# A change to a kernel

A Trainium2 kernel in raw Bass. Each change is traced through the code before it is run; then its result is given, and at the end why.

## The inputs

From the reference program:

~~~python
D_MODEL = 1024
BATCH = 1
SEQ = 512
DEPTH = 1
CHUNK = 64
Q_BLOCK = 128
MEM_TOKENS = 256
D_MIX = D_MODEL
RWKV_HEAD = 64
RWKV_WIDTH = D_MIX // 2
RWKV_HEADS = RWKV_WIDTH // RWKV_HEAD
DECAY_LORA = 64
AAA_LORA = 64
GATE_LORA = 128
RWKV_COLS = 3 * RWKV_WIDTH + DECAY_LORA + AAA_LORA + GATE_LORA
GN_EPS = 64e-5
DIFF_WIDTH = D_MIX - RWKV_WIDTH
DIFF_HEADS = 4
DIFF_VDIM = DIFF_WIDTH // DIFF_HEADS
DIFF_QKDIM = DIFF_VDIM // 2
DIFF_COLS = 3 * DIFF_WIDTH
D_IN_TOTAL = RWKV_COLS + DIFF_COLS
MEM_HEADS = 4
MEM_HEAD_DIM = D_MODEL // MEM_HEADS
D_FF = 4 * D_MODEL
RMS_EPS = 1e-5
NEG_INF = -1e30
DEPTH_2 = 2
HEAD_DIM = 128
EPS = 1e-6
N_HEADS_A = 4
A_WIDTH = N_HEADS_A * HEAD_DIM
IDX_HEADS = 8
IDX_DIM = 64
IDX_TOPK_MAX = 256
N_HEADS_B = 4
GLA_DK = 64
GLA_DV = 128
GLA_GATE_RANK = 16
GLA_TAU = 16.0
B_WIDTH = N_HEADS_B * GLA_DV
N_HEADS_C = 8
C_WIDTH = N_HEADS_C * HEAD_DIM
SB_QBLOCK = 128
ROPE_THETA = 500000.0
ROPE_FRACTION = 4
D_FF_2 = 4 * D_MODEL
def setup_inputs(seed=0):
    out = dict(first_inputs(seed))
    for name, value in second_inputs(seed + 1).items():
        if name != "x":
            out[name + "_2"] = value
    return out
def setup_inputs(seed=0):
    import zlib
    import numpy as np
    out = dict(_drawn_inputs(seed))
    spreads = {}
    factors = {'a0': 2.705,
     'k_k': 2.719,
     'lnx_b': 4.222,
     'norm_mem_w': 6.081,
     'norm_src_w': 4.614,
     'gq_a_2': 8.0,
     'gk_a_2': 8.0,
     'g_gla_2': 6.909,
     'gq_c_2': 8.0,
     'gk_c_2': 8.0}
    for name, (base, spread) in spreads.items():
        noise = np.random.default_rng([zlib.crc32(name.encode()), seed]).standard_normal(out[name].shape)
        drawn = base * np.exp(spread * noise) if base else spread * noise
        out[name] = __import__('jax').numpy.asarray(drawn.astype(out[name].dtype))
    for name, factor in factors.items():
        out[name] = (out[name] * factor).astype(out[name].dtype)
    return out
~~~

## The kernel

This version passes the check below. Parts that the changes do not touch are left out, as marked.

~~~python
from contextlib import ExitStack
import math
import numpy as np
import concourse.bass as bass
from concourse import mybir
F32 = mybir.dt.float32
F32R = mybir.dt.float32r
ACT = mybir.ActivationFunctionType
ALU = mybir.AluOpType
AX = mybir.AxisListType
P = 128
S = 512
KT = 8
TT = S // P
MEM = 256
RING = 4
BODY = 8
DEC = math.exp(-0.5)
NEG = -1.0e30
STREAM = [("rwkv_lora", 2), ("rwkv_k", 4), ("rwkv_r", 4), ("rwkv_v", 4),
          ("diff_q", 4), ("diff_k", 4), ("diff_v", 4), ("mem_k", 8), ("out", 8),
          ("mem_v", 8), ("mem_q", 8), ("mem_o", 8),
# ... lines 23 to 28 left out
UNIT = {}
UNITS = 0
# ... lines 31 to 33 left out
STREAM_UNITS = -(-UNITS // BODY) * BODY
CONSTS = [("ones", 128), ("scalars", 8), ("ident", 128), ("bd_ones", 128), ("rope_a", 128), ("rope_i", 128),
# ... lines 36 to 39 left out
FIRST_CONSTS = 136
CO = {}
N_CONST = 0
# ... lines 43 to 45 left out
VECS = [("norm_mix", 8), ("norm_mem", 8), ("norm_src", 8), ("norm_mlp", 8), ("norm_final", 8),
# ... lines 47 to 50 left out
VO = {}
N_VEC = 0
# ... lines 53 to 56 left out
SC = {"eps1": 0, "eps2": 1, "gn": 2, "kkb": 3, "one": 4}
KK_SCALE = 65536.0
def constants():
    c = np.zeros((P, N_CONST), np.float32)
    def put(name, a):
        o, n = CO[name]
        c[:, o:o + n] = a.reshape(P, n)
# ... lines 64 to 107 left out
    def __init__(self, sems, own):
        self.sems, self.own, self.n, self.latest = sems, own, {}, None
    def inc(self, name=None):
        name = name or self.own
        self.n[name] = self.n.get(name, 0) + 1
        self.latest = (self.sems[name], self.n[name])
        return self.sems[name], 1
def build(nc, x_d, mem_d, w_d, c_d, v_d, out_d, stop=None):
    ctx = ExitStack()
    with ctx:
        def sb(name, shape):
            return ctx.enter_context(nc.sbuf_tensor(name, shape, F32))
        PART = 16
        def sb_both(name, shape):
            offset = nc.sbuf_base
            t = sb(name, shape)
            return t, [nc.alloc_sbuf_tensor_at(f"{name}_r{a}", [P, min(PART, shape[1] - a), S], F32R, offset=offset + a * S * 4)
                       for a in range(0, shape[1], PART)]
        H = sb("H", [P, KT, S])
        HN, (HNR,) = sb_both("HN", [P, KT, S])
        W = sb("W", [P, RING, KT * P])
        WH = ctx.enter_context(nc.sbuf_tensor("WH", [P, 2, KT * P], F32R))
        WL = ctx.enter_context(nc.sbuf_tensor("WL", [P, 2, KT * P], F32R))
        NA = 61
        AR, AR_PARTS = sb_both("AR", [P, NA, S])
        C = sb("C", [P, N_CONST])
        V = sb("V", [P, N_VEC])
        SM = sb("SM", [P, 192])
        PB = [ctx.enter_context(nc.psum_tensor(f"PB{i}", [P, S], F32)) for i in range(8)]
# ... lines 137 to 150 left out
        sems = {n: ctx.enter_context(nc.semaphore(n)) for n in names}
        x_in = [ctx.enter_context(nc.semaphore(f"x_in{i}")) for i in range(KT // 2)]
        slot_loaded = [ctx.enter_context(nc.semaphore(f"slot_loaded{i}")) for i in range(RING)]
        def cst(name, a=0, b=None):
            o, n = CO[name]
            return C[:, o + a:o + (n if b is None else b)]
        def vec(name, a=0, b=None):
            o, n = VO[name]
            return V[:, o + a:o + (n if b is None else b)]
        def sc(name):
            return cst("scalars", SC[name], SC[name] + 1)
        flat = AR[:, :, :].rearrange("p a n -> p (a n)")
        PW = S + 1
        PX = flat[:, 0:14 * PW].rearrange("p (m n) -> p m n", n=PW)
        LORA, GD, K0, R0, V0 = 0, 1, 2, 6, 10
        SIG, CS, AG, KK, BON, GT = (AR[:, a:a + 4, :] for a in (15, 19, 23, 27, 31, 35))
        TMP = AR[:, 39:41, :]
        DQ, DK, DV = (AR[:, a:a + 4, :] for a in (41, 45, 49))
        SQ, ACC, LN, RS = AR[:, 48:56, :], AR[:, 56, :], AR[:, 57, :], AR[:, 58, :]
        PR1, PR2, PT, OSQ, OLN = AR[:, 53:55, :], AR[:, 55:57, :], AR[:, 57:59, :], AR[:, 59, :], AR[:, 60, :]
        def arr(a, b):
            return AR_PARTS[a // PART][:, a % PART:a % PART + b - a, :]
        MAH, MAL, RL = arr(0, 16), arr(16, 32), AR[:, 59:61, :]
        STEPS = {"diff": [(h, t) for h in range(4) for t in range(TT)],
                 "mem": [(h, t) for h in range(4) for t in range(TT)],
                 "A": [(h, t) for t in range(TT) for h in range(4)],
                 "C": [(h, t) for h in range(8) for t in range(TT)]}
        MAPS = {"diff": 2, "mem": 1, "A": 1, "C": 0}
        BASE, EXPB, s0, e0 = {}, {}, 0, 0
        for a in STEPS:
            BASE[a], EXPB[a] = s0, e0
            s0 += len(STEPS[a])
            e0 += len(STEPS[a]) * MAPS[a]
        PIPE = 3
        N_MIX, N_SRC, N_MEM, N_MLP, N_FINAL, N_MIX0, N_FFN0, N_MIX1, N_FFN1 = range(9)
        RES = {N_MEM: 0, N_MLP: 8, N_FINAL: 16, N_FFN0: 24, N_MIX1: 32, N_FFN1: 40, None: 48}
        LAMP, LAME, NLAM, SUBW, KA1 = SM[:, 0:2], SM[:, 2:4], SM[:, 4:5], SM[:, 5:6], SM[:, 6:10]
        ECH = SM[:, 16:48].rearrange("p (a c) -> p a c", c=8)
        def nmax(i, m=0, n=1):
            return SM[:, 48 + 2 * (i % 4) + m:48 + 2 * (i % 4) + m + n]
        def psum_of(i, m=0, n=1):
            return SM[:, 56 + 2 * (i % 4) + m:56 + 2 * (i % 4) + m + n]
        def recip(i, m=0, n=1):
            return SM[:, 64 + 2 * (i % 4) + m:64 + 2 * (i % 4) + m + n]
        def tile(t):
            return slice(t * P, (t + 1) * P)
        def pk(a, n=1, w=None):
            return AR[:, a:a + n, :].rearrange("p a (h n) -> p (a h) n", n=w)
        AQ, BQ = pk(41, 4, 256), pk(45, 4, 256)
        TI, UI, XI = pk(49, 2, 128), pk(51, 2, 128), pk(53, 2, 128)
        TOKA, TOKB, TOKK, TOKV = (pk(a, 1, 128) for a in (55, 56, 57, 58))
        BP, KP = pk(59, 1, 128), pk(60, 1, 128)
        TA, W1, SA, P1 = pk(39, 1, 128), pk(40, 1, 128), pk(18, 1, 128), pk(14 + 7, 1, 128)
        GS = [pk(a, 1, 128) for a in (15, 16, 17)]
        TG = pk(19, 1, 128)
        mview = AR[:, 0:8, :].rearrange("p a (b m) -> p (a b) m", m=MEM)
        MT, MN = mview[:, 0:8, :], mview[:, 8:16, :]
        MK = AR[:, 8:12, :].rearrange("p a (b m) -> p (a b) m", m=MEM)
        MV = AR[:, 19:23, :].rearrange("p (t a) n -> p t (a n)", t=2)
        MNH = arr(40, 44).rearrange("p a (b m) -> p (a b) m", m=MEM)
        MNL = arr(4, 8).rearrange("p a (b m) -> p (a b) m", m=MEM)
        MQ, MO = AR[:, 48:56, :], AR[:, 40:48, :]
        MPR, MPT = AR[:, 32:34, :], AR[:, 34:36, :]
        SPLITS = {"mix": [53, 54, 55, 56, 57, 59, 60, 58], "src": None, "out": range(24, 32), "mem": range(24, 32),
# ... lines 215 to 217 left out
        SPLIT_NO = {name: n for n, name in enumerate(SPLITS)}
        def x_full(x, k):
            return MN[:, k, :] if x == "src" else MO[:, k, :] if x == "mo" else CQ[:, k, :] if x == "oc" else HN[:, k, :]
        def x_hi(x, k):
            return MNH[:, k, :] if x == "src" else arr(SPLITS[x][k], SPLITS[x][k] + 1)[:, 0, :]
        def x_lo(x, k):
            plane = 40 + k if x == "mo" else k if x == "oc" else None
            return MNL[:, k, :] if x == "src" else HNR[:, k, :] if plane is None else arr(plane, plane + 1)[:, 0, :]
        IQ, IK, MISC = AR[:, 0:4, :], AR[:, 4, :], AR[:, 47, :]
        QA, KA, VA = AR[:, 6:10, :], AR[:, 10:14, :], AR[:, 14:18, :]
        GQ, GK, GV, OG = AR[:, 18:20, :], AR[:, 20:22, :], AR[:, 22:26, :], AR[:, 26:30, :]
        SCORE, RLU, T1 = AR[:, 30:34, :], AR[:, 35:37, :], AR[:, 37, :]
        WORK, EQ = AR[:, 35, :], AR[:, 36, :]
        SQA, RA, GB = AR[:, 38:40, :], AR[:, 40:42, :], AR[:, 42:44, :]
        GE = [AR[:, 44:46, :], AR[:, 46:48, :]]
        GQE, GKE, ATT = AR[:, 48:50, :], AR[:, 50:52, :], AR[:, 52:56, :]
        GEB, GED = AR[:, 0:2, :], AR[:, 2:4, :]
        GKT = AR[:, 38:40, :].rearrange("p a (t n) -> p (a t) n", n=256)
        GSH = AR[:, 40:42, :].rearrange("p a (t n) -> p (a t) n", n=256)
        GSQ = AR[:, 44:48, :]
        APR, APT = AR[:, 35:37, :], AR[:, 38:40, :]
        IW = SM[:, 80:112].rearrange("p (t h) -> p t h", h=8)
        TOP = SM[:, 112:120]
        NGT = SM[:, 120:121]
        GQS, GCS = SM[:, 121:122], SM[:, 122:123]
        VT = {"diff": 0, "mem": 4, "ab": 12, "c": 20}
        EV2 = 50
        EV3 = EV2 + 30
        LEVELS = [None, 1, 2, 4, 8, 16, 32, 64]
        LEVEL_AT = {11 + 2 * l: l for l in range(8)}
        INDEX_STEPS = [(t, h) for t in range(1, TT) for h in range(8)]
        def rope_plane(j):
            return IQ[:, j, :] if j < 4 else IK if j == 4 else QA[:, j - 5, :] if j < 9 else KA[:, j - 9, :]
        CQ, CK, CV = AR[:, 0:8, :], AR[:, 8:16, :], AR[:, 16:24, :]
        CL, CN, CPR = (AR[:, a:a + 4, :] for a in (24, 28, 32))
        CR, CSQ, CRS = (AR[:, a:a + 2, :] for a in (36, 38, 40))
        CPT = AR[:, 42:46, :]
        C_ROUNDS = range(-4, 19)
        def PT_of(name):
            return {"diff": PT, "mem": MPT, "A": APT}[name]
# ... lines 258 to 277 left out
            def split_unit(i, j):
                pool.wait_ge(slot_loaded[j % RING], 16 * (BODY // RING * i + (j // RING + 1)))
                if not isinstance(i, int) or j >= 2:
                    pool.wait_ge(sems["w_used"], BODY * i + (j - 1))
                w = W[:, j % RING, :]
                pool.tensor_tensor(WH[:, j % 2, :], w, ones, ALU.mult).then_inc(sems["w_round"], 1)
                pool.wait_ge(sems["w_round"], BODY * i + (j + 1))
                pool.tensor_tensor(WL[:, j % 2, :], w, WH[:, j % 2, :].bitcast(F32), ALU.subtract)\
                    .then_inc(sems["w_split"], 1)
# ... lines 287 to 294 left out
        def _(act):
            A = Count(sems, "act_step")
            ends = [0]
            def end_stage():
                ends[0] += 1
                act.drain().then_inc(sems["stage"], 1)
                act.wait_ge(sems["stage"], 3 * ends[0])
            def f(out, in_, func, **k):
                return act.activation(out, in_, func, **k)
            def rstd(n, eps, w=S):
                act.wait_ge(sems["norm_ms"], n + 1)
                f(LN[:, 0:w], PB[4][:, 0:w], ACT.Ln, scale=1.0 / 1024, bias=sc(eps)).then_inc(*A.inc())
                act.wait_ge(*A.latest)
                f(RS[:, 0:w], LN[:, 0:w], ACT.Exp, scale=-0.5).then_inc(*A.inc("norm_rs"))
            def round_x(x, norm=None):
                for k in range(KT):
                    if norm is not None:
                        act.wait_ge(sems["norm_out"], norm * KT + k + 1)
                    f(x_hi(x, k), x_full(x, k), ACT.Copy).then_inc(*A.inc("x_hi"))
            def used(name, i):
                act.wait_ge(sems["w_used"], UNIT[name] + i + 1)
# ... lines 316 to 327 left out
            for m in range(14):
                used("rwkv_lora", m)
                f(PX[:, m, 1:PW], PB[m % 4][:, :], ACT.Copy).then_inc(*A.inc("ev_act"))
                if m == 5:
                    act.wait_ge(sems["lora_in"], 2)
# ... lines 333 to 340 left out
            for p in range(4):
                act.wait_ge(sems["prep_mm"], 8 + p + 1)
                f(GT[:, p, :], PB[4 + p][:, :], ACT.Copy).then_inc(*A.inc("prep_act"))
            for m in range(4):
                used("diff_q", m)
                f(DQ[:, m, :], PB[(14 + m) % 4][:, :], ACT.Copy, scale=0.125).then_inc(*A.inc("ev_act"))
            for p in range(4):
                act.wait_ge(sems["kkln_in"], p + 1)
                f(CS[:, p, :], CS[:, p, :], ACT.Ln).then_inc(*A.inc())
            act.wait_ge(*A.latest)
            for p in range(4):
                f(CS[:, p, :], CS[:, p, :], ACT.Exp, scale=-0.5, bias=sc("kkb")).then_inc(*A.inc("kk_rs"))
            for m in range(4):
                used("diff_k", m)
                f(DK[:, m, :], PB[(18 + m) % 4][:, :], ACT.Copy).then_inc(*A.inc("ev_act"))
            for p in range(4):
                act.wait_ge(sems["cs_ready"], p + 1)
                f(SIG[:, p, :], SIG[:, p, :], ACT.Exp, scale=-DEC).then_inc(*A.inc("exp_ready"))
                if p >= 2:
                    act.wait_ge(sems["exp_used"], p - 1)
                f(TMP[:, p % 2, :], CS[:, p, :], ACT.Exp, scale=DEC).then_inc(*A.inc("exp_ready"))
                f(CS[:, p, :], CS[:, p, :], ACT.Exp, scale=-DEC).then_inc(*A.inc("exp_ready"))
            for m in range(5):
                if m < 4:
                    used("diff_v", m)
                    f(DV[:, m, :], PB[(22 + m) % 4][:, :], ACT.Copy).then_inc(*A.inc("vt_ev"))
                if m:
                    act.wait_ge(sems["vt_tr"], VT["diff"] + m)
                    f(DV[:, m - 1, :], PB[4 + (m - 1) % 2][:, :], ACT.Copy).then_inc(*A.inc("ev_act"))
            def tr_evac(name, j, n, bank=0):
                b = BASE[name]
                act.wait_ge(sems["tr_mm"], b + j + 1)
                if j >= 2:
                    act.wait_ge(sems["pv_mm"], b + j - 1)
                f(PT_of(name)[:, j % 2, 0:n * P], PB[bank][:, 0:n * P], ACT.Copy).then_inc(*A.inc("tr_ev"))
            steps = STEPS["diff"]
            for i in range(len(steps) + PIPE + 2):
                if i < len(steps):
                    w = (steps[i][1] + 1) * P
                    act.wait_ge(sems["sc_max"], i + 1)
                    if i >= 2:
                        act.wait_ge(sems["tr_mm"], i - 1)
                    f(PR1[:, i % 2, 0:w], PB[4 + 2 * (i % 2)][:, 0:w], ACT.Exp, bias=nmax(i, 0), accum_out=psum_of(i, 0))\
                        .then_inc(*A.inc("sc_exp"))
                    f(PR2[:, i % 2, 0:w], PB[5 + 2 * (i % 2)][:, 0:w], ACT.Exp, bias=nmax(i, 1), accum_out=psum_of(i, 1))\
                        .then_inc(*A.inc("sc_exp"))
                if 2 <= i < len(steps) + 2:
                    tr_evac("diff", i - 2, steps[i - 2][1] + 1)
                j = i - PIPE
                if 0 <= j < len(steps) and steps[j][1] == TT - 1:
                    h = steps[j][0]
                    act.wait_ge(sems["pv_mm"], j + 1)
                    if h:
                        act.wait_ge(sems["on_mm"], h)
                    f(OSQ, PB[2 + h % 2][:, :], ACT.Square).then_inc(*A.inc("on_sq"))
                j = i - PIPE - 1
                if 0 <= j < len(steps) and steps[j][1] == TT - 1:
                    h = steps[j][0]
                    act.wait_ge(sems["on_mm"], h + 1)
                    if h:
                        act.wait_ge(sems["on_out"], h)
                    f(OLN, PB[1][:, :], ACT.Ln, scale=1.0 / P, bias=sc("eps1")).then_inc(*A.inc())
                    act.wait_ge(*A.latest)
                    f(OLN, OLN, ACT.Exp, scale=-0.5).then_inc(*A.inc("on_rs"))
            end_stage()
            for t in range(TT):
                for n, dst in enumerate((TOKA, TOKV, TOKB, TOKK)):
                    act.wait_ge(sems["ch_tr"], 4 * t + n + 1)
                    f(dst, PB[4 + n][:, :].rearrange("p (a n) -> p a n", n=P), ACT.Copy).then_inc(*A.inc("ch_trev"))
                act.wait_ge(sems["w1_mm"], 3 * t + 1)
                f(P1, PB[7][:, :].rearrange("p (a n) -> p a n", n=P), ACT.Copy).then_inc(*A.inc("w1_ev"))
                act.wait_ge(sems["w1_mm"], 3 * t + 2)
                f(TA, PB[5][:, :].rearrange("p (a n) -> p a n", n=P), ACT.Copy).then_inc(*A.inc("w1_ev"))
                act.wait_ge(sems["w1_mm"], 3 * t + 3)
                f(W1, PB[6][:, :].rearrange("p (a n) -> p a n", n=P), ACT.Copy, scale=-1.0).then_inc(*A.inc("w1_ev"))
                act.wait_ge(sems["y_mm"], t + 1)
                f(HN[:, 0:4, tile(t)], PB[7][:, :].rearrange("p (a n) -> p a n", n=P), ACT.Copy).then_inc(*A.inc("y_ev"))
                end_stage()
            act.dma_start(MT, mem_d).then_inc(sems["mem_in"], 16)
# ... lines 420 to 437 left out
            for m in range(8):
                used("mem_k", m)
                f(MK[:, m, :], PB[m % 4][:, 0:MEM], ACT.Copy).then_inc(*A.inc("ev_act"))
            act.preload_act_table_set("natural_log")
            for k in range(KT):
# ... lines 443 to 446 left out
            for m in range(9):
                if m < 8:
                    used("mem_v", m)
                    f(MV[:, :, tile(m)], PB[m % 4][:, 0:MEM].rearrange("p (t n) -> p t n", t=2), ACT.Copy).then_inc(*A.inc("vt_ev"))
                if m:
                    act.wait_ge(sems["vt_tr"], VT["mem"] + m)
                    f(MV[:, :, tile(m - 1)], PB[5 + (m - 1) % 2][:, 0:MEM].rearrange("p (t n) -> p t n", t=2), ACT.Copy)\
                        .then_inc(*A.inc("ev_act"))
            def mem_query(m):
                used("mem_q", m)
                f(MQ[:, m, :], PB[6 + m % 2][:, :], ACT.Copy, scale=1.0 / 16).then_inc(*A.inc("ev_act"))
            mem_query(0)
            mem_query(1)
# ... lines 460 to 486 left out
            def mlp(n, nxt, eps):
                for half in range(2):
                    done = 32 * n + 16 * half
                    up = UNIT[f"up{n}{'ab'[half]}"]
                    def hidden_tile(i, j):
                        act.wait_ge(sems["w_used"], i * 4 + (up + j + 1))
                        if not isinstance(i, int) or j >= 2:
                            act.wait_ge(sems["mlp_a"], i * 4 + (done + j - 1))
                        act.activation(RL[:, j % 2, :], PB[j][:, :], ACT.Relu).then_inc(sems["relu"], 1)
                        act.wait_ge(sems["relu"], i * 4 + (done + j + 1))
                        act.activation(RL[:, j % 2, :], RL[:, j % 2, :], ACT.Square).then_inc(sems["hid_sq"], 1)
                        act.wait_ge(sems["hid_sq"], i * 4 + (done + j + 1))
                        hi = MAH[:, i * 4 + j, :] if isinstance(i, int) else MAH[:, bass.ds(i * 4 + j, 1), :].rearrange("p a n -> p (a n)")
                        act.activation(hi, RL[:, j % 2, :], ACT.Copy).then_inc(sems["hid_hi"], 1)
                    for j in range(4):
                        hidden_tile(0, j)
# ... lines 503 to 521 left out
            round_x("ab", N_MIX0)
            def ev2(i, out, scale=1.0, func=ACT.Copy):
                act.wait_ge(sems["w_used"], UNIT["i_q"] + i + 1)
                f(out, PB[i % 2][:, :], func, scale=scale).then_inc(*A.inc("ev_act"))
            def head_rstd(j, bank, out, done, nm, nr):
                act.wait_ge(sems[nm], j + 1)
                if j >= 2:
                    act.wait_ge(sems[done], j - 1)
                f(out, PB[bank][:, :], ACT.Ln, scale=1.0 / P, bias=sc("eps2")).then_inc(*A.inc())
                act.wait_ge(*A.latest)
                f(out, out, ACT.Exp, scale=-0.5).then_inc(*A.inc(nr))
            for i in range(30):
# ... lines 534 to 538 left out
                if 19 <= i < 27:
                    last_v = VA[:, i - 19, :] if i < 23 else GV[:, i - 23, :]
                    act.wait_ge(sems["vt_tr"], VT["ab"] + i - 18)
                    f(last_v, PB[2][:, :], ACT.Copy).then_inc(*A.inc("ev_act"))
                if 18 <= i < 26:
                    act.wait_ge(sems["w_used"], UNIT["i_q"] + i + 1)
                    f(dst, PB[i % 2][:, :], ACT.Copy).then_inc(*A.inc("vt_ev"))
                elif i < 26:
                    ev2(i, dst, s_)
# ... lines 548 to 564 left out
                if 10 <= i < 18:
                    j = i - 10
                    if j >= 2:
                        act.wait_ge(sems["a_mm"], j - 1)
                    act.wait_ge(sems["ev_act"], EV2 + i + 1)
                    f(SQA[:, j % 2, :], dst, ACT.Square).then_inc(*A.inc("a_sq"))
                if 11 <= i < 19:
# ... lines 572 to 599 left out
            for i in range(len(steps) + PIPE):
# ... lines 601 to 609 left out
                if i >= PIPE:
                    h, t = steps[i - PIPE]
                    act.wait_ge(sems["pv_mm"], b + i - PIPE + 1)
                    f(HN[:, h, tile(t)], PB[3 + (i - PIPE) % 2][:, 0:P], ACT.Copy).then_inc(*A.inc("o_ev"))
            act.wait_ge(*A.latest)
            act.wait_ge(sems["gla_out"], 4)
# ... lines 616 to 627 left out
            def c_transposed(j):
                w = (steps[j][1] + 1) * P
                act.wait_ge(sems["tr_mm"], b + j + 1)
                if j >= 4:
                    act.wait_ge(sems["pv_mm"], b + j - 3)
                f(CPT[:, j % 4, 0:w], PB[0][:, 0:w], ACT.Copy).then_inc(*A.inc("tr_ev"))
            def c_rms(c, hd):
                act.wait_ge(sems["c_nm"], 2 * hd + c + 1)
                if hd:
                    act.wait_ge(sems["c_sc"], 2 * hd + c - 1)
                f(CRS[:, c, :], PB[7][:, :], ACT.Ln, scale=1.0 / P, bias=sc("eps2")).then_inc(*A.inc("c_rln"))
            for r in C_ROUNDS:
# ... lines 640 to 667 left out
                if r % 2 == 0 and 0 <= hd - 1 < 8:
                    act.wait_ge(sems["vt_tr"], VT["c"] + hd)
                    f(CV[:, hd - 1, :], PB[7][:, :], ACT.Copy).then_inc(*A.inc("ev_act"))
                if r % 2 == 0 and hd < 8:
                    for c, x in enumerate((CQ, CK)):
                        act.wait_ge(sems["w_used"], UNIT["c_in"] + 3 * hd + c + 1)
                        f(x[:, hd, :], PB[2 + c][:, :], ACT.Copy).then_inc(*A.inc("ev_act"))
                        act.wait_ge(*A.latest)
                        if hd:
                            act.wait_ge(sems["c_nm"], 2 * hd + c - 1)
                        f(CSQ[:, c, :], x[:, hd, :], ACT.Square).then_inc(*A.inc("c_sq"))
                if r % 2 and hd < 8:
                    c_rms(0, hd)
                    act.wait_ge(sems["w_used"], UNIT["c_in"] + 3 * hd + 3)
                    f(CV[:, hd, :], PB[2][:, :], ACT.Copy).then_inc(*A.inc("vt_ev"))
                    c_rms(1, hd)
                if r >= 3:
                    h, t = steps[2 * r - 6]
                    act.wait_ge(sems["pv_mm"], b + 2 * r - 4)
                    f(CQ[:, h, t * P:(t + 2) * P], PB[1][:, 0:2 * P], ACT.Copy).then_inc(*A.inc("o_ev"))
            act.wait_ge(*A.latest)
            round_x("oc")
# ... lines 690 to 698 left out
        def _(dve):
            D = Count(sems, "dve_step")
            ends = [0]
            def end_stage():
                ends[0] += 1
                dve.drain().then_inc(sems["stage"], 1)
                dve.wait_ge(sems["stage"], 3 * ends[0])
            def tt(out, a, b, op):
                return dve.tensor_tensor(out, a, b, op)
            def stt(out, a, scalar, b, op0, op1):
                return dve.scalar_tensor_tensor(out, a, scalar, b, op0, op1)
            def ts(out, a, s1, s2, op0, op1=None):
                if op1 is None:
                    return dve.tensor_scalar(out, a, s1, None, op0)
                return dve.tensor_scalar(out, a, s1, s2, op0, op1)
            def add_squares(n, k, w=S):
                dve.wait_ge(sems["norm_sq"], n * KT + k + 1)
                if k:
                    dve.wait_ge(*D.latest)
                    tt(ACC[:, 0:w], SQ[:, 0, 0:w] if k == 1 else ACC[:, 0:w], SQ[:, k, 0:w], ALU.add)\
                        .then_inc(*D.inc("norm_acc" if k == KT - 1 else None))
            def rest(x, k):
                dve.wait_ge(sems["x_hi"], SPLIT_NO[x] * KT + k + 1)
                tt(x_lo(x, k), x_full(x, k), x_hi(x, k).bitcast(F32), ALU.subtract).then_inc(*D.inc("x_lo"))
            def scale_out(n, src, w, width=S, x=None):
                dve.wait_ge(sems["norm_rs"], n + 1)
                for k in range(KT):
                    stt(x_full(x, k) if x else src(k), src(k), vec(w, k, k + 1), RS[:, 0:width], ALU.mult, ALU.mult)\
                        .then_inc(*D.inc("norm_out"))
                if x:
                    for k in range(KT):
                        rest(x, k)
            def residual(n, unit, bank, per=1):
                for k in range(KT):
                    dve.wait_ge(sems["w_used"], UNIT[unit] + per * (k + 1))
                    tt(H[:, k, :], H[:, k, :], PB[bank(k)][:, :], ALU.add).then_inc(*D.inc("norm_h"))
                    if k:
                        add_squares(n, k - 1)
                add_squares(n, KT - 1)
            def rd(out, in_, op, negate=False):
                return dve.tensor_reduce(out, in_, AX.X, op, negate=negate)
            def mlp(n):
# ... lines 741 to 767 left out
            def shift(m, name=None):
                dve.wait_ge(sems["ev_act"], m + 1)
                cur = PX[:, m, 1:PW]
                tt(TMP[:, m % 2, :], PX[:, m, 0:S], cur, ALU.subtract).then_inc(*D.inc())
                dve.wait_ge(*D.latest)
                stt(cur, TMP[:, m % 2, :], vec("mu", m, m + 1), cur, ALU.mult, ALU.add).then_inc(*D.inc(name))
# ... lines 774 to 818 left out
            for i in range(len(steps) + PIPE + 2):
# ... lines 820 to 829 left out
                if 0 <= j < len(steps):
# ... lines 831 to 835 left out
                    dve.wait_ge(*D.latest)
                    ts(PR2[:, j % 2, 0:w], PR2[:, j % 2, 0:w], recip(j, 1), None, ALU.mult).then_inc(*D.inc())
                    dve.wait_ge(*D.latest)
                    stt(PR1[:, j % 2, 0:w], PR1[:, j % 2, 0:w], recip(j, 0), PR2[:, j % 2, 0:w], ALU.mult, ALU.add)\
                        .then_inc(*D.inc("prob"))
                j = i - PIPE - 1
                if 0 <= j < len(steps) and steps[j][1] == TT - 1:
                    h = steps[j][0]
                    dve.wait_ge(sems["on_rs"], h + 1)
                    stt(HN[:, 4 + h, :], PB[2 + h % 2][:, :], SUBW, OLN, ALU.mult, ALU.mult).then_inc(*D.inc("on_out"))
            end_stage()
            for g in GS:
                dve.memset(g, 0.0).then_inc(*D.inc())
            dve.wait_ge(*D.latest)
            def two(bank):
                return PB[bank][:, :].rearrange("p (a n) -> p a n", n=256)
            def four(bank):
                return PB[bank][:, :].rearrange("p (a n) -> p a n", n=P)
            def heads4(x, q):
                return x[:, q::2, :]
# ... lines 856 to 864 left out
                def masked(n, count, bank):
                    dve.wait_ge(sems["ch_aq"], 10 * t + count)
                    h = 4 * (n % 4 // 2) + n % 2
                    tt((AQ if n < 4 else BQ)[:, h:h + 3:2, :], two(bank), masks, ALU.mult).then_inc(*D.inc("ch_aqev"))
# ... lines 869 to 928 left out
            for i in range(len(steps) + 1):
                if i < len(steps):
                    dve.wait_ge(sems["sc_mm"], BASE["mem"] + i + 1)
                    rd(nmax(i), PB[4 + i % 2][:, 0:MEM], ALU.max, negate=True).then_inc(*D.inc("sc_max"))
                if i:
                    j = i - 1
# ... lines 935 to 952 left out
            def rope(j):
                kind = "i" if j < 5 else "a"
                x = rope_plane(j)
                dve.wait_ge(sems["rope_mm"], j + 1)
                tt(T1, PB[3][:, :], cst("sin_" + kind), ALU.mult).then_inc(*D.inc())
                tt(x, x, cst("cos_" + kind), ALU.mult).then_inc(*D.inc())
                dve.wait_ge(*D.latest)
                tt(x, x, T1, ALU.add).then_inc(*D.inc("rope_ev"))
# ... lines 961 to 976 left out
            def rel(l, dst):
                s = LEVELS[l]
                g = GB.rearrange("p a (g n) -> p (a g) n", n=2 * s)
                tt(dst.rearrange("p a (g n) -> p (a g) n", n=2 * s), g, g[:, :, s - 1:s].to_broadcast([P, 1024 // (2 * s), 2 * s]),
                   ALU.subtract).then_inc(*D.inc("lv_d"))
# ... lines 982 to 1001 left out
            def a_scale(j):
                x = rope_plane(5 + j)
                dve.wait_ge(sems["a_rs"], j + 1)
                stt(x, x, GQS if j < 4 else vec("gk_a"), RA[:, j % 2, :], ALU.mult, ALU.mult).then_inc(*D.inc("a_sc"))
            def topk_round(t, n):
                w = (t + 1) * P
                src = SCORE[:, t, 0:w] if n == 0 else WORK[:, 0:w]
                dve.wait_ge(*D.latest)
                dve.max(TOP, src).then_inc(*D.inc())
                dve.wait_ge(*D.latest)
                if n < 15:
                    dve.match_replace(WORK[:, 0:w], TOP, src, -3.0e38).then_inc(*D.inc())
                else:
                    topk_end(t)
# ... lines 1016 to 1083 left out
            for i in range(len(steps) + 1):
                if i < len(steps):
# ... lines 1086 to 1093 left out
                    dve.wait_ge(*D.latest)
                    rd(nmax(i), pb[:, 0:w], ALU.max, negate=True).then_inc(*D.inc("sc_max"))
                if i:
                    j = i - 1
# ... lines 1098 to 1112 left out
            def c_scale(c, h):
                x = (CQ, CK)[c][:, h, :]
                dve.wait_ge(sems["c_rs"], 2 * h + c + 1)
                stt(x, x, (GCS, vec("gk_c"))[c], CRS[:, c, :], ALU.mult, ALU.mult).then_inc(*D.inc("c_sc"))
# ... lines 1117 to 1149 left out
        def _(pe):
            T = Count(sems, None)
# ... lines 1152 to 1154 left out
            def end_stage():
                ends[0] += 1
                pe.drain().then_inc(sems["stage"], 1)
                pe.wait_ge(sems["stage"], 3 * ends[0])
                for b in range(8):
                    free[b] = None
            def take(b):
                if free[b] is not None:
                    pe.wait_ge(sems[free[b][0]], free[b][1])
                    free[b] = None
            def mm(out, lhsT, rhs, start=True, stop=True, **k):
                return pe.matmul(out, lhsT, rhs, start=start, stop=stop, **k)
            def tr(out, in_):
                return pe.transpose(out, in_, cst("ident"))
            def weights(u, j):
                pe.wait_ge(sems["w_split"], u + 1)
                return lambda k: (WH[:, j % 2, tile(k)], WL[:, j % 2, tile(k)])
            def first_pair(banks, x, u, width=S):
                def part(n, wi, xi, start=False, stop=False):
                    for k in range(KT):
                        if n == 0 and wi == 0:
                            pe.wait_ge(sems[("x_hi", "x_lo")[xi]], SPLIT_NO[x] * KT + k + 1)
                        ins = pe.matmul(PB[banks[n]][:, 0:width], (WH, WL)[wi][:, (u + n) % 2, tile(k)],
                                        (x_hi, x_lo)[xi](x, k)[:, 0:width], start=start and k == 0, stop=stop and k == KT - 1)
                    return ins
# ... lines 1180 to 1185 left out
                part(1, 1, 0, start=True)
                part(0, 0, 1, stop=True).then_inc(sems["w_used"], 1)
                part(1, 0, 0)
                part(1, 0, 1, stop=True).then_inc(sems["w_used"], 1)
            def product(out, lhs, rhs, start=True, stop=True):
                for k in range(KT):
                    (lh, ll), (rh, rl) = lhs(k), rhs(k)
                    pe.matmul(out, lh, rl, start=start and k == 0, stop=False)
                    pe.matmul(out, ll, rh, start=False, stop=False)
                for k in range(KT):
                    ins = pe.matmul(out, lhs(k)[0], rhs(k)[0], start=False, stop=stop and k == KT - 1)
                return ins
            def planes_of(x, a=0, b=S):
                return lambda k: (x_hi(x, k)[:, a:b], x_lo(x, k)[:, a:b])
            def project(n, bank0, ev, x, first=True, width=S, banks=4, evbase=0):
                for m in range(n):
                    u = unit[0]
                    b = (bank0 + m) % banks
                    if first and m == 0:
                        first_pair((b, (b + 1) % banks), x, u, width)
                    elif not first or m > 1:
                        take(b)
                        product(PB[b][:, 0:width], weights(u, u), planes_of(x, 0, width)).then_inc(*T.inc("w_used"))
                    unit[0] += 1
                    free[b] = (ev, evbase + m + 1)
            def to_tokens(bank, src, n, ev, tiles=TT):
                pe.wait_ge(sems["vt_ev"], n + 1)
                take(bank)
                for t in range(tiles):
                    last = tr(PB[bank][:, tile(t)], src(t))
                last.then_inc(*T.inc("vt_tr"))
                free[bank] = ("ev_act", ev)
            def norm_sum(n, width=S):
                pe.wait_ge(sems["norm_acc"], n + 1)
                mm(PB[4][:, 0:width], cst("ones"), ACC[:, 0:width]).then_inc(*T.inc("norm_ms"))
                free[4] = ("norm_rs", n + 1)
# ... lines 1222 to 1226 left out
            def prep(n, lhsT, rhs, w=S):
                b = 4 + n % 4
                take(b)
                mm(PB[b][:, :], lhsT, rhs).then_inc(*T.inc("prep_mm"))
                free[b] = ("prep_act", n + 1) if n < 12 else ("kkln_in", n - 11) if n < 16 else ("prep_dve", n - 15)
            project(14, 0, "ev_act", "mix")
            pe.wait_ge(sems["sig_ready"], 1)
            for p in range(4):
                prep(p, vec("dec_aaa_up", p * P, (p + 1) * P)[0:64], PX[0:64, LORA, 1:PW])
            for p in range(4):
                prep(4 + p, vec("dec_aaa_up", p * P, (p + 1) * P)[64:128], PX[64:128, LORA, 1:PW])
            for p in range(4):
                prep(8 + p, vec("g_up", p * P, (p + 1) * P), PX[:, GD, 1:PW])
            project(4, 14, "ev_act", "mix", first=False, evbase=14)
            pe.wait_ge(sems["c_rest"], 16)
            for p in range(4):
                pe.wait_ge(sems["kk_sq"], p + 1)
                prep(12 + p, cst("bd_ones"), CS[:, p, :])
            project(4, 18, "ev_act", "mix", first=False, evbase=18)
            for p in range(4):
                pe.wait_ge(sems["bonus_in"], p + 1)
                prep(16 + p, cst("bd_ones"), BON[:, p, :])
            for m in range(5):
                if m < 4:
                    project(1, 22 + m, "vt_ev", "mix", first=False, evbase=VT["diff"] + m)
                if m:
                    to_tokens(4 + (m - 1) % 2, lambda t: DV[:, m - 1, tile(t)], VT["diff"] + m - 1, 22 + m)
            steps = STEPS["diff"]
            for i in range(len(steps) + PIPE + 1):
                j = i - PIPE - 1
                if 0 <= j < len(steps) and steps[j][1] == TT - 1:
                    h = steps[j][0]
                    pe.wait_ge(sems["on_sq"], h + 1)
                    take(1)
                    mm(PB[1][:, :], cst("ones"), OSQ).then_inc(*T.inc("on_mm"))
                    free[1] = ("on_rs", h + 1)
                if i < len(steps):
                    h, t = steps[i]
                    w = (t + 1) * P
                    if i == 0:
                        pe.wait_ge(sems["ev_act"], 26)
                    for m in range(2):
                        b = 4 + 2 * (i % 2) + m
                        take(b)
                        r = slice(64 * m, 64 * m + 64)
                        last = mm(PB[b][:, 0:w], DQ[r, h, tile(t)], DK[r, h, 0:w])
                        if m:
                            last.then_inc(*T.inc("sc_mm"))
                        free[b] = ("sc_exp", 2 * (i + 1))
                if 2 <= i < len(steps) + 2:
                    j = i - 2
                    pe.wait_ge(sems["prob"], j + 1)
                    take(0)
                    for k in range(steps[j][1] + 1):
                        last = tr(PB[0][:, tile(k)], PR1[:, j % 2, tile(k)])
                        if k == steps[j][1]:
                            last.then_inc(*T.inc("tr_mm"))
                    free[0] = ("tr_ev", j + 1)
                j = i - PIPE
                if 0 <= j < len(steps):
                    h, t = steps[j]
                    pe.wait_ge(sems["tr_ev"], j + 1)
                    b = 2 + h % 2
                    if t == 0:
                        take(b)
                    for k in range(t + 1):
                        last = mm(PB[b][:, tile(t)], DV[:, h, tile(k)], PT[:, j % 2, tile(k)], start=k == 0, stop=k == t)
                        if k == t:
                            last.then_inc(*T.inc("pv_mm"))
                    if t == TT - 1:
                        free[b] = ("on_out", h + 1)
            end_stage()
            def bank4(b, p):
                return PB[b][:, p * P:(p + 1) * P]
            alpha, beta = (lambda p, t: KK[:, p, tile(t)]), (lambda p, t: AG[:, p, tile(t)])
            def px(m, t, lo=0, n=P):
                return PX[:, m, 1 + t * P + lo:1 + t * P + lo + n]
            for t in range(TT):
                for n, src in enumerate((alpha, lambda p, t: px(V0 + p, t), lambda p, t: BP[:, p, :], lambda p, t: KP[:, p, :])):
                    if n >= 2:
                        pe.wait_ge(sems["ch_in"], 2 * t + n - 1)
                    for p in range(4):
                        last = tr(bank4(4 + n, p), src(p, t))
                        if p == 3:
                            last.then_inc(*T.inc("ch_tr"))
                def head_products(n, bank):
                    for e in range(2):
                        h = 4 * (n % 4 // 2) + n % 2 + 2 * e
                        p, r = h // 2, slice(64 * (h % 2), 64 * (h % 2) + 64)
                        lhsT = (beta(p, t) if n < 4 else px(K0 + p, t))[r]
                        o = 256 * e
                        mm(PB[bank][:, o:o + P], lhsT, alpha(p, t)[r])
                        last = mm(PB[bank][:, o + P:o + 256], lhsT, px(R0 + p, t)[r])
                        if e:
                            last.then_inc(*T.inc("ch_aq"))
# ... lines 1322 to 1429 left out
            for i in range(len(steps) + PIPE):
                if i < len(steps):
                    h, t = steps[i]
                    b = 4 + i % 2
                    take(b)
                    pe.wait_ge(sems["ev_act"], evb + 16 + 2 * h + 2)
                    for j in range(2):
                        last = mm(PB[b][:, 0:MEM], MQ[:, 2 * h + j, tile(t)], MK[:, 2 * h + j, :], start=j == 0, stop=j == 1)
# ... lines 1438 to 1474 left out
                    def up_unit(i, j):
                        if half == 0 and isinstance(i, int) and j < 2:
                            if done and j == 0:
                                pe.wait_ge(sems["relu"], done)
                            if j == 0:
                                first_pair((0, 1), x, up)
                            return
                        w = weights(i * 4 + (up + j), j)
                        if done or not isinstance(i, int):
                            pe.wait_ge(sems["relu"], i * 4 + (done + j - 3))
                        product(PB[j][:, :], w, planes_of(x)).then_inc(sems["w_used"], 1)
# ... lines 1486 to 1518 left out
            def rope_mm(j):
                if j < 5:
                    pe.wait_ge(sems["ev_act"], EV2 + j + 1)
                else:
                    pe.wait_ge(sems["a_sc"], j - 4)
                take(3)
                mm(PB[3][:, :], cst("rope_i" if j < 5 else "rope_a"), rope_plane(j)).then_inc(*T.inc("rope_mm"))
                free[3] = ("rope_ev", j + 1)
            for i in range(30):
# ... lines 1528 to 1533 left out
                if i == 7:
                    pe.wait_ge(sems["ev_act"], EV2 + 6)
                    for t in range(TT):
                        last = tr(PB[2][:, tile(t)], MISC[:, tile(t)])
# ... lines 1538 to 1590 left out
                if i == 27:
                    pe.wait_ge(sems["ev_act"], EV2 + 26)
                    for t in range(3):
                        if t == 0 or t == 2:
# ... lines 1595 to 1662 left out
            def c_transpose(j):
                pe.wait_ge(sems["c_prob"], j + 1)
                take(0)
                for k in range(steps[j][1] + 1):
                    last = tr(PB[0][:, tile(k)], CPR[:, j % 4, tile(k)])
                    if k == steps[j][1]:
                        last.then_inc(*T.inc("tr_mm"))
                free[0] = ("tr_ev", b0 + j + 1)
            def c_norm(c, hd):
                pe.wait_ge(sems["c_sq"], 2 * hd + c + 1)
                take(7)
                mm(PB[7][:, :], cst("ones"), CSQ[:, c, :]).then_inc(*T.inc("c_nm"))
                free[7] = ("c_rln", 2 * hd + c + 1)
            for r in C_ROUNDS:
# ... lines 1677 to 1690 left out
                for j in (2 * r - 6, 2 * r - 5):
                    if j >= 0:
                        h, t = steps[j]
                        pe.wait_ge(sems["tr_ev"], b0 + j + 1)
                        pe.wait_ge(sems["ev_act"], EV3 + 3 * h + 3)
                        if j >= 2 and j % 2 == 0:
                            pe.wait_ge(sems["o_ev"], 32 + j // 2)
# ... lines 1698 to 1719 left out
def planes(a):
    a = np.ascontiguousarray(np.asarray(a).T)
    return np.ascontiguousarray(a.reshape(a.shape[0] // P, P, a.shape[1]).transpose(1, 0, 2))
def units(w):
    k, n = w.shape
    a = w.reshape(k // (KT * P), KT, P, n // P, P).transpose(3, 0, 2, 1, 4)
    return a.reshape(-1, P, KT * P)
# ... lines 1727 to 1758 left out
    def put(name, a):
        o, n = VO[name]
        v[:, o:o + n] = a.reshape(n, P).T
# ... lines 1762 to 1786 left out
def kernel(**inputs):
# ... lines 1788 to 1793 left out
    aps = [nc.dram_tensor(n, a.shape, F32, kind="ExternalInput").ap() for n, a in arrays.items()]
    out = nc.dram_tensor("h_out", (P, KT, S), F32, kind="ExternalOutput").ap()
# ... lines 1796 to 1800 left out
~~~

## The check

Each version is built for the chip and then run in the instruction-level simulator with its race detector on. The run must end, and the outputs must be finite and agree with the reference within bounds. A version can fail by a data race, a semaphore race, a deadlock, NaN or inf, wrong values, a read of memory that it has not written, or a refusal by the build. The simulator fills memory that was never written with NaN and refuses most reads of bytes that still belong to an earlier tile.

## Change 1, to the kernel above

~~~diff
--- before.py
+++ after.py
@@ -167,7 +167,8 @@
         TMP = AR[:, 39:41, :]
         DQ, DK, DV = (AR[:, a:a + 4, :] for a in (41, 45, 49))
         SQ, ACC, LN, RS = AR[:, 48:56, :], AR[:, 56, :], AR[:, 57, :], AR[:, 58, :]
-        PR1, PR2, PT, OSQ, OLN = AR[:, 53:55, :], AR[:, 55:57, :], AR[:, 57:59, :], AR[:, 59, :], AR[:, 60, :]
+        PR1, PR2, PT, OSQ, OLN = AR[:, 15:17, :], AR[:, 17:19, :], AR[:, 19:21, :], AR[:, 21, :], AR[:, 22, :]
+        DIFF_V_AT = {1: 1, 5: 2, 9: 3}
         def arr(a, b):
             return AR_PARTS[a // PART][:, a % PART:a % PART + b - a, :]
         MAH, MAL, RL = arr(0, 16), arr(16, 32), AR[:, 59:61, :]
@@ -360,13 +361,15 @@
                     act.wait_ge(sems["exp_used"], p - 1)
                 f(TMP[:, p % 2, :], CS[:, p, :], ACT.Exp, scale=DEC).then_inc(*A.inc("exp_ready"))
                 f(CS[:, p, :], CS[:, p, :], ACT.Exp, scale=-DEC).then_inc(*A.inc("exp_ready"))
-            for m in range(5):
-                if m < 4:
+            def diff_values(m, tokens):
+                if not tokens:
                     used("diff_v", m)
-                    f(DV[:, m, :], PB[(22 + m) % 4][:, :], ACT.Copy).then_inc(*A.inc("vt_ev"))
-                if m:
-                    act.wait_ge(sems["vt_tr"], VT["diff"] + m)
-                    f(DV[:, m - 1, :], PB[4 + (m - 1) % 2][:, :], ACT.Copy).then_inc(*A.inc("ev_act"))
+                    f(DV[:, m, :], PB[1][:, :], ACT.Copy).then_inc(*A.inc("vt_ev"))
+                else:
+                    act.wait_ge(sems["vt_tr"], VT["diff"] + m + 1)
+                    f(DV[:, m, :], PB[1][:, :], ACT.Copy).then_inc(*A.inc("ev_act"))
+            diff_values(0, False)
+            diff_values(0, True)
             def tr_evac(name, j, n, bank=0):
                 b = BASE[name]
                 act.wait_ge(sems["tr_mm"], b + j + 1)
@@ -384,8 +387,12 @@
                         .then_inc(*A.inc("sc_exp"))
                     f(PR2[:, i % 2, 0:w], PB[5 + 2 * (i % 2)][:, 0:w], ACT.Exp, bias=nmax(i, 1), accum_out=psum_of(i, 1))\
                         .then_inc(*A.inc("sc_exp"))
+                if i - 1 in DIFF_V_AT:
+                    diff_values(DIFF_V_AT[i - 1], True)
                 if 2 <= i < len(steps) + 2:
                     tr_evac("diff", i - 2, steps[i - 2][1] + 1)
+                if i in DIFF_V_AT:
+                    diff_values(DIFF_V_AT[i], False)
                 j = i - PIPE
                 if 0 <= j < len(steps) and steps[j][1] == TT - 1:
                     h = steps[j][0]
@@ -1246,11 +1253,8 @@
             for p in range(4):
                 pe.wait_ge(sems["bonus_in"], p + 1)
                 prep(16 + p, cst("bd_ones"), BON[:, p, :])
-            for m in range(5):
-                if m < 4:
-                    project(1, 22 + m, "vt_ev", "mix", first=False, evbase=VT["diff"] + m)
-                if m:
-                    to_tokens(4 + (m - 1) % 2, lambda t: DV[:, m - 1, tile(t)], VT["diff"] + m - 1, 22 + m)
+            project(1, 1, "vt_ev", "mix", first=False, evbase=VT["diff"])
+            to_tokens(1, lambda t: DV[:, 0, tile(t)], VT["diff"], 23)
             steps = STEPS["diff"]
             for i in range(len(steps) + PIPE + 1):
                 j = i - PIPE - 1
@@ -1264,7 +1268,11 @@
                     h, t = steps[i]
                     w = (t + 1) * P
                     if i == 0:
-                        pe.wait_ge(sems["ev_act"], 26)
+                        pe.wait_ge(sems["ev_act"], 22)
+                if i - 1 in DIFF_V_AT:
+                    m = DIFF_V_AT[i - 1]
+                    to_tokens(1, lambda t: DV[:, m, tile(t)], VT["diff"] + m, 23 + m)
+                if i < len(steps):
                     for m in range(2):
                         b = 4 + 2 * (i % 2) + m
                         take(b)
@@ -1289,12 +1297,15 @@
                     b = 2 + h % 2
                     if t == 0:
                         take(b)
+                        pe.wait_ge(sems["ev_act"], 23 + h)
                     for k in range(t + 1):
                         last = mm(PB[b][:, tile(t)], DV[:, h, tile(k)], PT[:, j % 2, tile(k)], start=k == 0, stop=k == t)
                         if k == t:
                             last.then_inc(*T.inc("pv_mm"))
                     if t == TT - 1:
                         free[b] = ("on_out", h + 1)
+                if i in DIFF_V_AT:
+                    project(1, 1, "vt_ev", "mix", first=False, evbase=VT["diff"] + DIFF_V_AT[i])
             end_stage()
             def bank4(b, p):
                 return PB[b][:, p * P:(p + 1) * P]
~~~

### Trace

1. Hunks in order.
 - Planes: `PR1, PR2, PT, OSQ, OLN` move from 53..60 to 15:17, 17:19, 19:21, 21 and 22 of `AR`; new dict `DIFF_V_AT = {1: 1, 5: 2, 9: 3}`.
 - ScalarE: the five-trip V loop becomes `diff_values(m, tokens)`, called for m=0 before the attention loop. It reads `PB[1]`, writes `DV[:, m, :]` and raises `vt_ev` or `ev_act`.
 - ScalarE attention loop: token copy at i-1 in the dict, first copy at i in the dict.
 - TensorE: only V head 0 is projected and transposed up front, in bank 1.
 - TensorE score step: the wait drops from `ev_act` 26 to 22; `to_tokens(1, ...)` is added at i = 2, 6, 10.
 - TensorE PV step: new wait `ev_act >= 23 + h` at t == 0; new `project(1, 1, ...)` at the end of i = 1, 5, 9, reading split "mix".

2. Do the `ev_act` counts fit? `rwkv_*` gives 14, `diff_q` 4, `diff_k` 4, so 22 before any V. Token copies make 23, 24, 25, 26 for m = 0..3. `to_tokens` stores `23 + m`, and the PV wait `23 + h` equals head h's own copy. The first score needs only Q and K, which is 22. All agree.

3. Bank 1 handover. `diff_k` m=3 lands in (18+3)%4 = 1 with `free[1] = ("ev_act", 22)`. The first `project` takes that and sets `vt_ev` 1; `to_tokens` waits `vt_ev` 1 and sets `ev_act` 23. At i=1 the project takes 23; at i=2 the transposes take `vt_ev` 2 and set 24. At i=5 and 6 the values are 24, then `vt_ev` 3 and 25. At i=7 `on_mm` for head 0 takes 25 and sets `("on_rs", 1)`. At i=9 the project takes `on_rs` 1; at i=10 the transposes set 26; at i=11 `on_mm` for head 1 takes 26. ScalarE's read of bank 1 for `OLN` at i=7 precedes `on_rs` 1, so every reuse is covered by a `take`.

4. Can this cycle? TensorE at i=2 waits `vt_ev` 2, which ScalarE raises at the end of its i=1. ScalarE's i=1 needs `sc_max` 2, from scores TensorE issued at i=1 before the project. ScalarE's i=2 needs `sc_max` 3 before `diff_values(1, True)`; TensorE issues score 2 right after the transposes, and those do not need that copy. `act.wait_ge(sems["tr_mm"], i - 1)` at i=2 asks for tr_mm 1, produced at TensorE i=2. At i=10 the same pattern holds: `vt_ev` 4 comes from ScalarE i=9, which needs `w_used` of the project at the end of TensorE i=9. That project takes `on_rs` 1, made at ScalarE i=7. PV for heads 1, 2, 3 starts at i = 7, 11, 15, after copies at i = 2, 6, 10. No cycle in the printed waits. The weight stream order also stays diff_v 0..3 and then `mem_k`.

5. Moved planes against `SIG` (15..18) and `CS` (19..22). ScalarE's last writes there are the Exp instructions, earlier on its own queue. The later readers are VectorE's, in lines left out. The first `PR1` write waits `sc_max` 1, raised by VectorE; the Trainium skill's PSUM page calls VectorE's queue strict FIFO, so earlier VectorE reads finish first if they stand before the loop, which the left-out lines decide. The chunk stage reuses 15..17 as `GS`, zeroed after `end_stage`, 18 as `SA`, 19 as `TG` and 21 as `P1`, so nothing printed there needs the old decay planes. Writers precede readers under the new names: Exp writes `PR1`/`PR2`, `tr_evac` writes `PT`, Square writes `OSQ`, Ln writes `OLN`.

6. What do the late projections read? `product(..., planes_of(x, 0, width))` uses `x_hi("mix", k)`, planes 53, 54, 55, 56, 57, 59, 60, 58, and `x_lo("mix", k)`. The hi planes are the ones the attention buffers have just vacated; `DV` ends at 52, so they survive. For "mix", `x_lo` has `plane = None`, hence `HNR[:, k, :]`. `HNR` is the alias from `HN, (HNR,) = sb_both("HN", ...)`: the low halves live in HN's own bytes, planes 0 to 7.

7. Does anything write `HN` inside the attention loop? Yes, VectorE: `stt(HN[:, 4 + h, :], PB[2 + h % 2][:, :], SUBW, OLN, ...)` with `j = i - PIPE - 1`. Head 0 has its last tile at j=3, so i=7, writing `HN[:, 4, :]`. Head 1 has j=7, so i=11. In the old code all four V projections finished before the attention loop, so this write fell on dead low halves.

8. Compare with each project. m=1 at TensorE i=1 and m=2 at i=5 precede the i=7 `on_mm`. The VectorE write waits `on_rs` 1, which follows `on_mm` 1, and TensorE's matmuls complete in program order; those two reads are safe. m=3 is at the end of TensorE i=9, after the head-0 `on_out`.

9. Is that write ordered before the m=3 read, or only racing with it? At TensorE i=9, before the project, PV with j=6 waits `tr_ev >= 7`. ScalarE raises tr_ev 7 in `tr_evac("diff", 6, ...)` at its i=8, after the Exp of i=8, which waits `sc_max` 9. VectorE raises that in its iteration 8 (the reduce itself is left out, though the mem loop's form and the count of one per step fix it). The `on_out` stands at the end of iteration 7 on the same FIFO queue. So the write lands before the read along a semaphore chain: not a race, and the same on every schedule.

10. Effect. For m=3 and k=4, `pe.matmul(out, lh, rl, ...)` multiplies the weights' high part by head 0's normalised attention output rather than by the residual left after rounding to float32r. The true low part is a small rounding remainder; the substitute is an RMS-normalised vector times `SUBW`, of ordinary size. An eighth of the contraction gets a spurious term comparable to the signal. `DV[:, 3, :]` is then wrong and finite, PV for head 3 carries it, and `HN[:, 7, :]` feeds the output projection.

11. Remaining places. The lambda's `m` is consumed inside `to_tokens` before the score loop rebinds it. Score banks 4..7 no longer host V transposes; their `free` entries come from `prep` as `prep_dve` and are taken at i = 0 and 1. An F32 write later read through an F32R alias might meet a builder check; the Trainium skill does not say so, and none is printed.

12. Weighing. Semaphore counts, bank 1 reuse and progress close. The certain fault is the overwritten low plane 4, read by the fourth V projection after an ordered write. The expectation is a run that ends with finite outputs that miss the reference. A race report is less likely because of the chain in step 9.

Verdict before the run: it gives wrong values (chance of passing: 4 in 100).

### Result

The version read memory that it had not written, or went out of bounds.

~~~text
RuntimeError: Attempt to read data for sbuf tensor HN_r0_49 (id: 8) accessed memory that's potentially conflicting with
  - HN (line 119, 
~~~

## Why change 1 failed

Another version passed the same check. Against the failing version:

~~~diff
--- before.py
+++ after.py
@@ -168,7 +168,7 @@
         DQ, DK, DV = (AR[:, a:a + 4, :] for a in (41, 45, 49))
         SQ, ACC, LN, RS = AR[:, 48:56, :], AR[:, 56, :], AR[:, 57, :], AR[:, 58, :]
         PR1, PR2, PT, OSQ, OLN = AR[:, 15:17, :], AR[:, 17:19, :], AR[:, 19:21, :], AR[:, 21, :], AR[:, 22, :]
-        DIFF_V_AT = {1: 1, 5: 2, 9: 3}
+        DIFF_V_AT = {1: 1, 3: 2, 5: 3}
         def arr(a, b):
             return AR_PARTS[a // PART][:, a % PART:a % PART + b - a, :]
         MAH, MAL, RL = arr(0, 16), arr(16, 32), AR[:, 59:61, :]
~~~

The late V projection reads bytes that were last written under another name. `sb_both` lays `HN` and `HN_r0` over the same bytes. For split "mix", `x_lo` returns `HNR[:, k, :]`, the rounding remainders that `rest` wrote through that alias.

In the attention loop VectorE writes `HN[:, 4 + h, :]` with `j = i - PIPE - 1`, so head 0 (j = 3) lands in `HN[:, 4, :]` at i = 7. With `DIFF_V_AT = {1: 1, 5: 2, 9: 3}` head 3's V is projected at i = 9, and its k = 4 product takes `HNR[:, 4, :]`. Those bytes now belong to `HN`, so the simulator refuses the read. The message names `HN_r0` and `HN`, not the instructions; in the printed code this is the only pair that fits, and the version that passes changes only when the V projections of heads 2 and 3 are issued. The deciding rule is the check's own: it refuses most reads of bytes that still belong to an earlier tile, and this one is among them.

`{1: 1, 3: 2, 5: 3}` puts the last projection at i = 5, ahead of TensorE's `on_mm` at i = 7, which the VectorE write waits for through `on_rs`. That is a cure: the remainders are read while they exist. By the code a chip would be harmed too, multiplying attention output as a low half and giving wrong, finite V for head 3 (not run).

The trace in hindsight. Steps 6 to 10 reach the real cause: the alias, the i = 7 write, the i = 9 read and the semaphore chain between them recount correctly. The way of failing was wrong.

Step 11 set the decisive point aside: "An F32 write later read through an F32R alias might meet a builder check; the Trainium skill does not say so, and none is printed." It considered only a builder check. The check's text, printed above the change, says that the simulator "refuses most reads of bytes that still belong to an earlier tile", and `alloc_sbuf_tensor_at` makes `HN` and `HN_r0` two separate tensors over those bytes. Most reads through one of bytes last written through the other stop the run before any output can be compared, and this one is among them, so step 12's "a run that ends with finite outputs" does not follow.

Step 5 left the old decay planes open; the passing version keeps the buffers in planes 15 to 22 and passes.

To carry over. When a change delays a read past other work, list every write to those bytes under every alias up to the new place of the read. If the last write went through a different tensor name, expect this simulator, which refuses most such reads, to stop the run before wrong values can appear.
